# A change to a kernel

A Trainium2 kernel in Tile. Each change is traced through the code before it is run; then its result is given, and at the end why.

## The inputs

From the reference program:

~~~python
D_MODEL = 1024
BATCH = 1
SEQ = 128
DEPTH = 2
DEC_BATCH = 1
DEC_SEQ = 1024
PAST_LEN = 128
GRID_W = 64
RWKV_HEAD = 64
N_RWKV = 4
D_RWKV = N_RWKV * RWKV_HEAD
LORA_W = 64
LORA_A = 64
GN_EPS = 64e-5
MLA_HEADS = 8
MLA_NOPE = 64
MLA_ROPE = 32
MLA_V = 64
D_MLA = MLA_HEADS * MLA_V
Q_RANK = 256
KV_RANK = 128
ROPE_BASE = 10000.0
ROPE_PAIRS_AXIS = MLA_ROPE // 4
SOFTMAX_SCALE = (MLA_NOPE + MLA_ROPE) ** -0.5
Q_BLOCK = 128
LRU_BLOCKS = 4
LRU_BLOCK = 64
D_LRU = LRU_BLOCKS * LRU_BLOCK
CONV_W = 4
CONV_LEFT = 2
LRU_C = 8.0
IN_SIZES = (D_RWKV, D_RWKV, D_RWKV, D_RWKV, Q_RANK, KV_RANK, MLA_ROPE, D_MLA, D_LRU, D_LRU)
D_IN = sum(IN_SIZES)
D_MIX = D_RWKV + D_MLA + D_LRU
ALPHA = (2 * DEPTH) ** 0.25
OUT_INIT = (8 * DEPTH) ** -0.25
LN_EPS = 1e-5
kernel_name = "hybrid_rwkv7_mla_rglru_diffusion_step"
~~~

The reference program's inputs, by name, type and shape:

~~~text
x_prompt: float32 [1, 128, 1024]
x_sample: float32 [1, 1024, 1024]
state_rwkv: float32 [1, 2, 2, 4, 64, 64]
cache_mla_ckv: float32 [1, 2, 128, 128]
cache_mla_krope: float32 [1, 2, 128, 32]
state_lru: float32 [1, 2, 2, 256]
c: float32 [1, 1024]
c_ctx: float32 [1024]
w_mod: float32 [2, 1024, 3072]
b_mod: float32 [2, 3072]
w_in: float32 [2, 1024, 2464]
rw_w0: float32 [2, 2, 256]
rw_w1: float32 [2, 2, 1024, 64]
rw_w2: float32 [2, 2, 64, 256]
rw_a0: float32 [2, 2, 256]
rw_a1: float32 [2, 2, 1024, 64]
rw_a2: float32 [2, 2, 64, 256]
rw_kk: float32 [2, 256]
rw_ka: float32 [2, 256]
rw_rk: float32 [2, 4, 64]
rw_lnx_g: float32 [2, 256]
rw_lnx_b: float32 [2, 256]
mla_qnorm: float32 [2, 256]
mla_wuq: float32 [2, 256, 768]
mla_kvnorm: float32 [2, 128]
mla_wukv: float32 [2, 128, 1024]
lru_conv_w: float32 [2, 4, 256]
lru_conv_b: float32 [2, 256]
lru_wa: float32 [2, 2, 4, 64, 64]
lru_ba: float32 [2, 2, 256]
lru_wx: float32 [2, 2, 4, 64, 64]
lru_bx: float32 [2, 2, 256]
lru_lambda: float32 [2, 2, 256]
w_out: float32 [2, 1024, 1024]
ln_g: float32 [2, 1024]
ln_b: float32 [2, 1024]
~~~

## The kernel

This version passes the check below. Parts that the changes do not touch are left out, as marked.

~~~python
import math
from contextlib import ExitStack
import numpy as np
import concourse.bass as bass
import concourse.tile as tile
from concourse import bass_utils, mybir
from concourse._compat import with_exitstack
F32 = mybir.dt.float32
F32R = mybir.dt.float32r
AF = mybir.ActivationFunctionType
ALU = mybir.AluOpType
AX = mybir.AxisListType
ADD, SUB, MUL, POW, MAX = ALU.add, ALU.subtract, ALU.mult, ALU.pow, ALU.max
L = 2
# ... lines 15 to 17 left out
NT = NS + NP
NTILE = NT // 128
KT = D // 128
BLK = 384
NBLK = NT // BLK
NCH = NT // 64
H = 8
ALPHA = (2 * L) ** 0.25
LN_EPS = 1e-5
RMS_EPS = 1e-6
GN_EPS = 64e-5
SM_SCALE = 96 ** -0.5
LWS = -0.5 * math.exp(-0.5)
# ... lines 31 to 36 stand in the diff
V_CW, V_CB, V_BA, V_BX, V_LAM, V_H0, NV = 41, 49, 51, 55, 59, 63, 67
C_ID, C_MASK, C_RST, C_SEL, C_HALF, C_KCOS, C_KSIN, C_OM, C_BM, NC_ = 0, 128, 384, 640, 642, 644, 788, 932, 940, 944
FT_LW, FT_LA, FT_K, FT_R, FT_G, FT_XL, FT_GL, FT_GM, NFT = 0, 1, 2, 4, 6, 8, 10, 12, 16
@with_exitstack
def hybrid_kernel(ctx: ExitStack, tc: tile.TileContext, x_in, cT_in, kc_in, rope_in, vec_in,
                  bgate_in, lnx_in, lngb_in, kvrow_in, wmod_in, wft_in, wtk_in, w2_in, wuq_in,
                  wukv_in, lruw_in, wout_in, st_in, ckvc_in, krc_in,
                  x_out, st_out, ckv_out, kr_out, lru_out, dbg=None, layers=L):
    nc = tc.nc
    dbg = dbg or {}
    PS = bass.MemoryType.PSUM
    cp = ctx.enter_context(tc.tile_pool(name="cp", bufs=1))
    sb = ctx.enter_context(tc.tile_pool(name="sb", bufs=1))
    dr = ctx.enter_context(tc.tile_pool(name="dr", bufs=1, space=bass.MemoryType.DRAM))
    pp = ctx.enter_context(tc.tile_pool(name="pp", bufs=1, space=PS))
    BUFS = {"t": 10, "rw2": 8, "q": 6, "pe": 4, "ls": 2, "ep": 2, "kp": 5, "mxb": 1, "sm": 6, "smr": 2, "abz": 2}
    WORDS = {"t": 3072, "rw2": 516, "ep": 256}
    uid = [0]
    def T(tag, shape, dt=F32, bufs=None):
        uid[0] += 1
        return sb.tile(shape, dt, name=f"{tag}_{uid[0]}", tag=tag, bufs=bufs or BUFS[tag])
    def shaped(v, shape):
        names = "abcdefg"[:len(shape) - 1]
        if len(names) == 1:
            return v
        return v.rearrange(f"p ({' '.join(names)}) -> p {' '.join(names)}", **dict(zip(names[:-1], shape[1:-1])))
    def W(tag, shape, dt=F32):
        n = int(np.prod(shape[1:]))
        return shaped(T(tag, [128, WORDS.get(tag, 512)], dt)[: shape[0], :n], shape)
    def cut(t, at, shape):
        return shaped(t[: shape[0], at:at + int(np.prod(shape[1:]))], shape)
    PB = {"a": 2, "b": 2, "pv": 1, "cx": 1, "rw": 2}
    def P(tag="a"):
        uid[0] += 1
        return pp.tile([128, 512], F32, name=f"ps_{tag}_{uid[0]}", tag=tag, bufs=PB[tag])
    dma = nc.sync.dma_start
    mm = nc.tensor.matmul
    act = nc.scalar.activation
    vtt, vts, vstt = nc.vector.tensor_tensor, nc.vector.tensor_scalar, nc.vector.scalar_tensor_tensor
    gtt = nc.gpsimd.tensor_tensor
# ... lines 77 to 81 left out
    ident = kc[:, C_ID:C_ID + 128]
    mask = kc[:, C_MASK:C_MASK + 256].rearrange("p (d c) -> p d c", d=2)
    rst = kc[:, C_RST:C_RST + 256]
# ... lines 85 to 106 left out
    def dram(shape, name, bufs=1):
        uid[0] += 1
        return dr.tile(shape, F32, name=f"{name}_{uid[0]}", tag=name, bufs=bufs)
# ... lines 110 to 130 left out
    def adaln(l, ada, n0, n1, tag, half_=None, pt=None):
# ... lines 132 to 169 left out
    def norm_x(l, i):
        st = T("sm", [128, 16])
# ... lines 172 to 178 left out
    def norm_u(l, modT, i, tag="rw2"):
        s = 0 if i < NS // 128 else 1
        for hf, xt in enumerate(xs_[l, i]):
            ps = P("rw")
            for j in range(4):
                nc.tensor.transpose(ps[:, 128 * j:128 * j + 128], xt[:, 128 * j:128 * j + 128], ident)
            uf = W(tag, [128, 4, 128])
            for j in range(4):
                k = 4 * hf + j
                act(uf[:, j, :], ps[:, 128 * j:128 * j + 128], AF.Identity, bias=modT[:, k, s:s + 1], scale=modT[:, 8 + k, s:s + 1])
# ... lines 189 to 195 left out
    for l in range(layers):
        last = l == L - 1
        vec, modT, gate_row = ada
        def vc(base, i=0, n=1):
            return vec[:, base + i:base + i + n]
        hv = sb.tile([128, 24], F32, name=f"hv{l}", tag="hv", bufs=2)
        nc.vector.tensor_scalar(hv[:, 0:8], vec[:, V_W0:V_W0 + 8], 0.5, None, op0=MUL)
        nc.vector.tensor_scalar(hv[:, 8:16], vec[:, V_BA:V_BA + 8], 0.5, None, op0=MUL)
        nc.vector.tensor_scalar(hv[:, 16:18], vec[:, V_KA:V_KA + 2], 0.5, None, op0=MUL)
        kah = hv[:, 16:18]
        omk = hv[:, 18:20]
        nc.vector.tensor_scalar(omk, kah, -1.0, 1.0, op0=MUL, op1=ADD)
        sp = sb.tile([128, 24], F32, name=f"sp{l}", tag="sp", bufs=2)
# ... lines 209 to 211 left out
        vtt(y_, lam, p_, op=ALU.min)
        act(y_, y_, AF.Exp)
        nc.vector.tensor_scalar(z_, y_, 2.0, None, op0=ADD)
        nc.vector.reciprocal(z_, z_)
        vtt(z_, z_, y_, op=MUL)
        vtt(z2, z_, z_, op=MUL)
        nc.vector.memset(m4sp, 1.0 / 17.0)
        for n_ in (15, 13, 11, 9, 7, 5, 3, 1):
            vtt(m4sp, m4sp, z2, op=MUL)
            nc.vector.tensor_scalar(m4sp, m4sp, 1.0 / n_, None, op0=ADD)
        vtt(m4sp, m4sp, z_, op=MUL)
        nc.vector.tensor_scalar(p_, p_, 0.0, -4.0, op0=MAX, op1=MUL)
        vstt(m4sp, m4sp, -8.0, p_, MUL, ADD)
        Ub = {}
        def make_u(i):
            b, bt = divmod(i, 3)
            if b not in Ub:
                Ub[b] = W("t", [128, KT, BLK], F32R), W("t", [128, KT, BLK], F32R)
            cs = slice(128 * bt, 128 * bt + 128)
            for hf, uf in enumerate(ufs[l, i] if (l, i) in ufs else norm_u(l, modT, i)):
# ... lines 232 to 245 stand in the diff
        ckvl = sb.tile([128, 1280], F32R, name=f"ckvl{l}", tag="ckvl", bufs=1)
        kvrow = sb.tile([128, 128], F32, name=f"kvrow{l}", tag="kvrow", bufs=1)
        dma(kvrow, kvrow_in[l:l + 1].to_broadcast([128, 128]))
        raw = W("ls", [128, 128])
        dma(raw, ckvc_in[l])
        nc.scalar.copy(ckvh[:, 0:128], raw)
        vtt(ckvl[:, 0:128], raw, ckvh[:, 0:128], op=SUB)
        def u_tile(i):
            h_, l_ = Ub[i // 3]
            cs = slice(128 * (i % 3), 128 * (i % 3) + 128)
            return [(h_[:, k, cs], l_[:, k, cs], wh[:, k, :], wl[:, k, :]) for k in range(KT)]
        krT_d = dram([32, NKS + 128], "krT_d")
        make_u(ORDER[0])
        for n_, i in enumerate(ORDER):
            for j in ORDER[n_ + 2:n_ + 3]:
                load_x(l, j)
            for j in ORDER[n_ + 1:n_ + 2]:
                make_u(j)
            for j in ORDER[n_ + 2:n_ + 3]:
                norm_x(l, j)
            if n_ == CQ_AT:
                w1 = W("t", [128, KT, 384], F32R), W("t", [128, KT, 384], F32R)
                load_split(*w1, wtk_in[l, :, :, 288:672])
            ps = P("a")
            ts_ = slice(128 * i, 128 * i + 128)
            mm3(ps[:, :288], u_tile(i))
            vt = W("pe", [128, 288])
            nc.scalar.copy(vt, ps[:, :288])
            dma(v_d[ts_].rearrange("t e f c -> t (e f c)"), vt[:, 0:256])
            kr = vt[:, 256:288]
            if i == NTILE - 1:
                dma(kr_out[l], kr)
            kx = kr.rearrange("p (j e) -> p j e", e=2)
            tr = W("ls", [128, 6, 16])
            ko = W("ep", [128, 16, 2])
            vtt(tr[:, 0], kx[:, :, 0], kcos[:, i], op=MUL)
            vtt(tr[:, 1], kx[:, :, 1], ksin[:, i], op=MUL)
            vtt(tr[:, 2], kx[:, :, 0], ksin[:, i], op=MUL)
            vtt(tr[:, 3], kx[:, :, 1], kcos[:, i], op=MUL)
            vtt(ko[:, :, 0], tr[:, 0], tr[:, 1], op=SUB)
            vtt(ko[:, :, 1], tr[:, 2], tr[:, 3], op=ADD)
            pt = P("b")
            nc.tensor.transpose(pt[:32, :128], ko.rearrange("p a b -> p (a b)"), ident)
            kT = W("ls", [32, 128])
            nc.scalar.copy(kT, pt[:32, :128])
            dma(krT_d[:, 128 + 128 * i:256 + 128 * i], kT)
        wh, wl = w1
        wq_t = [T("t", [128, 3072], F32R) for _ in range(2)]
# ... lines 294 to 303 left out
        def queries(b, g):
# ... lines 305 to 314 left out
            else:
# ... lines 316 to 319 left out
                t1, t2 = W("pe", [128, BLK]), W("pe", [128, BLK])
# ... lines 321 to 357 left out
        def lru_conv(f, c0, n, tag):
# ... lines 359 to 368 left out
            for j in range(1, 4):
                vstt(xc, xp[:, j:j + n], vc(V_CW, 2 * j + f), xc, MUL, ADD)
            return xc
        def lru_piece(f, p):
            n = NP if p == 2 else 512
            if p == 0:
                lw_ = W("q", [128, 4, 128])
                dma(lw_, lruw_in[l, f])
                lru[f] = dict(w=lw_, xc=[lru_conv(f, 512 * j, 512, "q") for j in range(2)])
            st = lru[f]
            lw_ = st["w"]
            xcs = [lru_conv(f, NS, NP, "rw2")] * 2 if p == 2 else [st["xc"][p], st["xc"][1 - p]]
            ab = []
            for e in range(2):
                ci = 2 * e + f
                xc = xcs[e]
                pr, pi = P("cx"), P("rw")
                mm(pr[:, :n], lhsT=lw_[:, e, :], rhs=xc, start=True, stop=True)
                mm(pi[:, :n], lhsT=lw_[:, 2 + e, :], rhs=xc, start=True, stop=True)
                tr, a_, q_ = W("rw2", [128, n]), W("rw2", [128, n]), W("rw2", [128, n])
                b_ = W("q" if p == 0 else "rw2", [128, n])
                act(tr, pr[:, :n], AF.Tanh, bias=hv[:, 8 + ci:9 + ci], scale=0.5)
                act(a_, tr, AF.Exp, bias=m4sp[:, ci:ci + 1], scale=m4sp[:, ci:ci + 1])
                act(tr, tr, AF.Tanh, bias=m4sp[:, ci:ci + 1], scale=m4sp[:, ci:ci + 1])
                gtt(q_, a_, a_, op=MUL)
                vstt(q_, q_, 1.0, tr, ADD, MUL)
                act(tr, pi[:, :n], AF.Tanh, bias=hv[:, 12 + ci:13 + ci], scale=0.5)
                vstt(b_, tr, 1.0, xc, ADD, MUL)
                ab.append((a_, b_, q_))
            for a_, b_, q_ in ab:
                act(q_, q_, AF.Sqrt, scale=-0.25)
            for e, (a_, b_, q_) in enumerate(ab):
                ci = 2 * e + f
                vtt(b_, b_, q_, op=MUL)
                h0 = 0.0 if p == 2 else vc(V_H0, ci) if p == 0 else st["h"][e][:, 511:512] if e == 0 else st["h"][e][:, 0:1]
                av, bv = (a_, b_) if e == 0 else (a_[:, ::-1], b_[:, ::-1])
                nc.vector.tensor_tensor_scan(bv, av, bv, h0, op0=MUL, op1=ADD)
            h = [b_ for _, b_, _ in ab]
            if p == 0:
                st["h"] = h
                return
            if p == 2:
                nc.vector.tensor_copy(lru_fin[:, f:f + 1], h[0][:, n - 1:n])
                nc.vector.tensor_copy(lru_fin[:, 2 + f:3 + f], h[1][:, 0:1])
            for c0, hf, hb in ((NS, h[0], h[1]),) if p == 2 else ((0, st["h"][0], h[1]), (512, h[0], st["h"][1])):
                gl = W("rw2", [128, n])
                dma(gl, gate_d[2 + f, :, c0:c0 + n])
                vtt(hf, hf, hb, op=ADD)
# ... lines 417 to 430 stand in the diff
                nt_ = min(3, NFT - n_)
                wh, wl = W("t", [128, KT, 384], F32R), W("t", [128, KT, 384], F32R)
                for q_ in range(nt_):
                    load_split(wh[:, :, 128 * q_:128 * q_ + 128], wl[:, :, 128 * q_:128 * q_ + 128], wft_in[l, order[n_ + q_]])
            o = 128 * (n_ % 3)
# ... lines 436 to 452 stand in the diff
                        i = 3 * j + q_
                        mm(ssk[:, 4 * i + 2 * f:4 * i + 2 * f + 2], lhsT=sq[:, 128 * q_:128 * q_ + 128], rhs=half, start=True, stop=True)
# ... lines 455 to 463 stand in the diff
                        mm(bps[:, 4 * i + 2 * f:4 * i + 2 * f + 2], lhsT=rk[:, 128 * q_:128 * q_ + 128], rhs=half, start=True, stop=True)
                elif FT_XL <= t < FT_XL + 2:
                    nc.scalar.copy(e, ps)
                    dma(xl_d[t - FT_XL, :, bs], e)
                else:
                    gi = t - FT_G if t < FT_XL else (t - FT_GL + 2)
                    act(e, ps, AF.Tanh, scale=0.5)
                    vstt(e, e, 1.0, ps, ADD, MUL)
                    dma(gate_d[gi, :, bs], e)
            if t == FT_R + 1:
                bt_ = T("smr", [128, 2, NTILE, 2])
                nc.vector.tensor_scalar(bt_.rearrange("p e i f -> p (i f) e"), bps[:, :36].rearrange("p (a e) -> p a e", e=2), 0.5, None, op0=MUL)
                for eo in range(2):
                    for q_ in range(2):
                        dma(bon[64 * eo:64 * eo + 64, q_::2, :], bt_[64 * q_:64 * q_ + 64, eo])
                inv = T("smr", [128, 36])
                nc.vector.tensor_scalar(inv, ssk[:, :36], 1e-24, None, op0=MAX)
                gtt(inv, inv, nhalf.to_broadcast([128, 36]), op=POW)
                pt = P("rw")
# ... lines 483 to 506 stand in the diff
        wk = [W("kp", [128, 512], F32R) for _ in range(2)]
        wv = [W("q", [128, 512], F32R) for _ in range(2)]
        for j, (wh_, wl_) in enumerate((wk, wv)):
            raw = W("ls", [128, 512])
            dma(raw, wukv_in[l, :, 512 * j:512 * j + 512])
            nc.scalar.copy(wh_, raw)
            vtt(wl_, raw, wh_, op=SUB)
        wk_h, wk_l = wk
        Vp = W("kp", [128, 512])
        V0, V1 = W("t", [128, 6, 512]), T("t", [128, 3072])
        ktT = [T("t", [128, 3072]) for _ in range(2)]
        kt = [shaped(t_[:, 0:2 * NKS].bitcast(F32R), [128, 2, NKS]) for t_ in ktT]
        def val(i):
            return V0[:, i, :] if i < 6 else V1[:, 512 * (i - 6):512 * (i - 5)] if i < 9 else Vp
        for i in range(10):
            ps = P("a")
            ks = slice(128 * i, 128 * i + 128)
            mm3(ps, [(ckvh[:, ks], ckvl[:, ks], wv[0], wv[1])])
            (nc.vector.tensor_copy if i % 2 else nc.scalar.copy)(val(i), ps)
        ktp = [t_[:, 2 * NKS:2 * NKS + 512].bitcast(F32R) for t_ in ktT]
        one = W("ls", [128, 512])
        nc.vector.memset(one[96:100], 1.0)
        ktz = [(k_[:, e], NKS) for k_ in kt for e in range(2)] + [(k_, 512) for k_ in ktp]
        for n_, (k_, n) in enumerate(ktz):
            nc.gpsimd.memset(k_[96:128, 0:n].bitcast(F32), 0.0)
            if n_ % 2 == 0:
                for o in range(0, n, 384):
                    m = min(384, n - o)
                    nc.gpsimd.tensor_copy(k_[96:100, o:o + m], one[96:100, :m])
        for o, n, src in ((0, 128, krc_in[l]), (128, 512, krT_d[:, 128:640]), (640, 512, krT_d[:, 640:1152]), (NKS, 128, krT_d[:, NKS:NKS + 128])):
            raw = W("pe", [128, 512])
            dma(raw[64:96, :n], src)
            for b in range(2):
                if o < NKS:
                    dh, dl, rr = kt[b][64:96, 0, o:o + n], kt[b][64:96, 1, o:o + n], raw[64:96, :n]
                else:
                    dh, dl = (k_[64:96, 256 * b:256 * b + 256].rearrange("p (h t) -> p h t", h=2) for k_ in ktp)
# ... lines 544 to 551 stand in the diff
        nc.vector.tensor_scalar(lnx, lnx, 0.5, None, op0=MUL)
        N_d = dram([2, 4, 2, 65, 64], "N_d")
        sets = [T("t", [128, 3072]) for _ in range(3)]
        s3, s4, s5 = (T("t", [128, 3072]) for _ in range(3))
        wsets = []
        for i in range(3):
# ... lines 558 to 568 stand in the diff
        U_ = cut(s5, 1792, [128, 16, 16])
        X = cut(s5, 2048, [128, 16, 16])
        XO = cut(s5, 2304, [128, 16, 16])
        Bdc = cut(s5, 2560, [128, 2, 8, 16])
        tmp = s5[:, 2816:2880]
        fl3 = lambda t: t.rearrange("p a b c -> p (a b c)")
# ... lines 575 to 646 stand in the diff
            for eo in range(2):
# ... lines 648 to 659 stand in the diff
                R_ = slice(64 * eo, 64 * eo + 64)
                dst = N_d[0, 0, eo, 0:64, :]
                dma(bass.AP(tensor=dst.tensor, offset=dst.offset, ap=[[64, 64], [2 * 4160, 8], [1, 64]]),
                    abz[R_].rearrange("p d s f t -> p (d s f) t"))
            for d in range(2):
                for eo in range(2):
                    R_ = slice(64 * eo, 64 * eo + 64)
                    gtt(Of[R_, d].rearrange("p a (b c) -> p a b c", b=4), abz[R_, d].rearrange("p s f (b c) -> p (s f) b c", b=4),
                        omask[R_, d, None, :, None].to_broadcast([64, 4, 4, 16]), op=MUL)
            for d in range(2):
                src = N_d[d, 0, 0, 0:1, 0:1]
                dma(U_[96 * d:96 * d + 32], bass.AP(tensor=src.tensor, offset=src.offset, ap=[[1040, 32], [64, 16], [1, 16]]))
# ... lines 672 to 674 left out
            for t in range(15, 0, -1):
                n = 16 - t
                tv = tmp[0:64, 0:t * n].rearrange("p (a b) -> p a b", a=t)
                vtt(tv, U_[0:64, 0:t, t:t + 1].to_broadcast([64, t, n]), X[0:64, t:t + 1, t:16].to_broadcast([64, t, n]), op=MUL)
                vtt(X[0:64, 0:t, t:16], X[0:64, 0:t, t:16], tv, op=ADD)
            nc.scalar.copy(XO[0:32], X[0:32])
            nc.vector.tensor_copy(flat(XO)[32:64], flat(X)[32:64, ::-1])
            nc.scalar.copy(XO[64:96], X[0:32].rearrange("p a b -> p b a"))
            nc.vector.tensor_copy(XO[96:128], X[32:64, ::-1, ::-1].rearrange("p a b -> p b a"))
            X_d = dram([2, 2, 4, 2, 64, 16], "X_d", 2)
            dma(X_d.rearrange("o d a e i j -> (o d a e i j)").rearrange("(p x) -> p x", p=128), flat(XO))
            for eo in range(2):
                dma(Bdc[64 * eo:64 * eo + 64], X_d[:, :, :, eo].rearrange("o d a i j -> i o (d a) j"))
            for o, t_, ttt in ((1, BdT, vtt), (0, Bd, gtt)):
                ttt(t_.rearrange("p d a (b j) -> p (d a) b j", b=4), Bdc[:, o, :, None, :].to_broadcast([128, 8, 4, 16]),
                    bmask[:, None, :, None].to_broadcast([128, 8, 4, 16]), op=MUL)
            def product(lhsT, rhs):
# ... lines 692 to 701 stand in the diff
            vtt(fl3(Y1), fl3(product(HT, Bd)), fl3(Bd), op=ADD)
            vtt(fl3(Y2), fl3(product(HT, Y1)), fl3(Bd), op=ADD)
            vtt(tt.rearrange("p d s f t -> p (d s f t)"), fl3(product(HT, Y2)), fl3(Bd), op=ADD)
        half_ = lambda eo: slice(64 * eo, 64 * eo + 64)
        def load_v(w, s, sv):
            f_, b_ = w["fc"][s], w["bc"][s]
            lo, hi = min(f_, b_), max(f_, b_)
            for eo in range(2):
                src = v_d[64 * lo:64 * lo + 1, eo]
                dma(sv[half_(1 - eo), eo].rearrange("p d f v -> p d (f v)"),
                    bass.AP(tensor=src.tensor, offset=src.offset, ap=[[256, 64], [64 * 256 * (hi - lo), 2], [1, 128]]))
            return w, s, sv if f_ < b_ else sv[:, :, ::-1]
        def set_state(st, ST):
            sv = st[2]
            nc.scalar.copy(sv[0:64, 0], ST[0:64])
            nc.scalar.copy(sv[64:128, 1], ST[64:128])
# ... lines 718 to 724 stand in the diff
            at = (s, 1 - s)
            v4 = lambda t: t.rearrange("p (d f v) -> p d f v", d=2, f=2)
            pR, pY = v4(pX[:, 0:256]), v4(pX[:, 256:512])
            if s:
                pR, pY = pY, pR
# ... lines 730 to 741 stand in the diff
                for eo in range(2):
                    h_ = half_(eo)
                    mm(pS[h_, d, f, :], lhsT=tt[h_, d, at[d], f, :], rhs=rs[h_, d, f, :], start=True, stop=True)
            nc.vector.tensor_copy(sv[0:64, 0], pS[0:64])
            nc.scalar.copy(sv[64:128, 1], pS[64:128])
            for d, f in units:
                for eo in range(2):
# ... lines 749 to 755 stand in the diff
                for eo in range(2):
                    h_ = half_(eo)
                    mm(pR[h_, d, f, :], lhsT=abr[h_, d, at[d], f, :], rhs=sv[h_, eo, d, f, :], start=True, stop=True)
            vtt(ys, pR, ys, op=ADD)
            dst = yr_d[0, w["fc"][s], 0:1, 0:1]
            dma(bass.AP(tensor=dst.tensor, offset=dst.offset, ap=[[128, 128], [128 * 128 * (NCH + w["bc"][s] - w["fc"][s]), 2], [1, 128]]),
                ys.rearrange("p d f v -> p d (f v)"))
            return SN
        def group_norm(c0, n):
            g = 2 * n
            y, y1 = W("rw2", [128, n, 128]), W("rw2", [128, n, 128])
            dma(y, yr_d[0, c0:c0 + n].rearrange("c p f -> p c f"))
            dma(y1, yr_d[1, c0:c0 + n].rearrange("c p f -> p c f"))
            vtt(y, y, y1, op=ADD)
            st = T("gst", [128, 8, 6], bufs=1)
            mv = T("gmv", [128, 8, 2], bufs=1)
            rs = T("smr", [128, 16])
            yv = y.rearrange("p c (f v) -> p (c f) v", f=2)
            for i_ in range(g):
                nc.vector.bn_stats(st[:, i_], yv[:, i_])
            for i_ in range(g):
                nc.vector.bn_aggr(mv[:, i_], st[:, i_:i_ + 1])
            rsqrt(rs[:, 0:g], mv[:, 0:g, 1], g, GN_EPS, "smr")
            for i_ in range(g):
                vts(yv[:, i_], yv[:, i_], mv[:, i_, 0:1], rs[:, i_:i_ + 1], op0=SUB, op1=MUL)
            y4 = y.rearrange("p c (f v) -> p c f v", f=2)
            vtt(y4, y4, lnx[:, 0, None].to_broadcast([128, n, 2, 64]), op=MUL)
            gtt(y4, y4, lnx[:, 1, None].to_broadcast([128, n, 2, 64]), op=ADD)
            vt = W("rw2", [128, n, 128])
# ... lines 785 to 787 left out
            gtt(vt8, vt8, bon[:, c0:c0 + n].rearrange("p c f -> p (c f)")[:, :, None].to_broadcast([128, g, 64]), op=MUL)
            vtt(yv, yv, vt8, op=ADD)
            for f in range(2):
                pt = P("rw")
                ptv = pt.rearrange("p (c e t) -> p c e t", c=4, e=2)
                for c in range(n):
                    nc.tensor.transpose(pt[0:64, 128 * c:128 * c + 128], y4[:, c, f], ident)
                gt = W("rw2", [128, n, 64])
                dma(gt.rearrange("p c t -> p (c t)"), gate_d[f, :, 64 * c0:64 * (c0 + n)])
                for eo in range(2):
                    R_ = slice(64 * eo, 64 * eo + 64)
                    vtt(gt[R_], ptv[0:64, 0:n, eo], gt[R_], op=MUL)
# ... lines 800 to 802 left out
        STp = new_state()
        nc.vector.memset(STp, 0.0)
        STs = new_state()
        dma(STs, st_in[l])
# ... lines 807 to 809 left out
        steps = {0: load_v(wsets[0], 0, svs[0])}
        set_state(steps[0], STp)
        invert(wsets[0])
        prep(1)
        for i in range(9):
            for s in range(2):
                q = 2 * i + s
                nxt = None
# ... lines 818 to 829 stand in the diff
                invert(wsets[(i + 1) % 3])
            if i == 6:
                group_norm(16, 2)
                group_norm(4, 4)
                group_norm(8, 4)
            if i == 7:
                group_norm(2, 2)
                group_norm(12, 2)
        if dbg.get("stop") == "rwkv":
            continue
        def keys(h):
            b = h % 2
            hs = slice(64 * h, 64 * h + 64)
            for o in range(0, NKS, 384):
                ps = P("a")
                mm3(ps[0:64, :384], [(wk_h[:, hs], wk_l[:, hs], ckvh[:, o:o + 384], ckvl[:, o:o + 384])])
                dh, dl = (kt[b][0:64, e, o:o + 384] for e in range(2))
                nc.scalar.copy(dh, ps[0:64, :384])
                vtt(dl, ps[0:64, :384], dh, op=SUB)
        def prompt_keys(g):
            ps = P("a")
            for j in range(4):
                hs = slice(64 * (4 * g + j), 64 * (4 * g + j) + 64)
                mm3(ps[0:64, 128 * j:128 * j + 128], [(wk_h[:, hs], wk_l[:, hs], ckvh[:, NKS:], ckvl[:, NKS:])])
            nc.scalar.copy(ktp[0][0:64], ps[0:64])
            vtt(ktp[1][0:64], ps[0:64], ktp[0][0:64], op=SUB)
        qs_ = [(W("q", [128, 512], F32R), W("q", [128, 512], F32R)) for _ in range(3)]
        for pair in qs_:
            for t_ in pair:
                nc.gpsimd.memset(t_[96:128].bitcast(F32), 0.0)
        def prep_unit(u):
            h, q0 = u["h"], u["q0"]
            qh, qo = qs_[u["i"] % 3]
            ql = qo[0:96].bitcast(F32)
            for d_, r0, n in ((qn_d, 0, 64), (qr_d, 64, 32)):
                if q0 < NS:
                    dma(ql[r0:r0 + n], d_[n * h:n * h + n, q0:q0 + 512])
                else:
                    dma(ql[r0:r0 + n].rearrange("p (h t) -> p h t", h=4), d_[n * h:n * (h + 4), q0:].rearrange("(h p) t -> p h t", h=4))
            nc.scalar.copy(qh[0:96], ql)
            gtt(qo[0:96], ql, qh[0:96], op=SUB)
            mx = T("sm", [128, 16])
            m1 = T("sm", [128, 16])
            if q0 < NS:
                for qt in range(4):
                    qc = qh[0:96, 128 * qt:128 * qt + 128]
                    p0, p1 = P("b"), P("b")
# ... lines 877 to 883 left out
                for qt in range(4):
                    cs = slice(128 * qt, 128 * qt + 128)
# ... lines 886 to 888 left out
            else:
                ps = P("b")
                for qt in range(4):
                    cs = slice(128 * qt, 128 * qt + 128)
# ... lines 893 to 899 left out
        def attend(u):
            h, q0, qh, qo = (u[n] for n in ("h", "q0", "qh", "qo"))
# ... lines 902 to 908 left out
            ls = None
            for j in range(nkt):
# ... lines 911 to 921 left out
                if ls is None:
                    ls = pe
                else:
                    sum_ = W("ls", [128, 512]) if j == 1 else ls
                    gtt(sum_, ls, pe, op=ADD)
                    ls = sum_
            o_ = W("ep", [128, 256])
            nc.scalar.copy(o_, pv[:, 0:256])
            pl = P("b")
# ... lines 931 to 956 left out
        for at, h in PROMPT_AT:
# ... lines 958 to 969 left out
        for i, u in enumerate(us):
            if i + 2 < len(us):
                prepare(i + 2)
            k_ = len(ada_todo) // (len(us) - i) + (len(ada_todo) % (len(us) - i) > 0)
# ... lines 974 to 1004 left out
        for n_, i in enumerate(ORDER):
# ... lines 1006 to 1024 left out
            st = T("sm", [128, 16])
# ... lines 1026 to 1075 left out
def _layout(x_prompt, x_sample, state_rwkv, cache_mla_ckv, cache_mla_krope, state_lru, c, c_ctx,
# ... lines 1077 to 1079 left out
    A = np.asarray
    C = np.ascontiguousarray
# ... lines 1082 to 1100 left out
    w2 = C(np.stack([A(rw_w2).reshape(L, 128, 256), A(rw_a2).reshape(L, 128, 256)], 2))
# ... lines 1102 to 1113 left out
    st = A(state_rwkv)[0].reshape(L, 2, 2, 2, 64, 64)
    st = C(st.transpose(0, 3, 5, 1, 2, 4).reshape(L, 128, 2, 2, 64))
# ... lines 1116 to 1126 left out
_OUTS = [(NT, D), (L, 128, 2, 2, 64), (L, 128, 128), (L, 128, 32), (L, 128, 4)]
def kernel(**inputs):
# ... lines 1129 to 1139 left out
    x, st, ckv, kr, lru = (np.asarray(r.results[0][f"out_{i}_dram"]) for i in range(len(_OUTS)))
    st = st.reshape(L, 2, 64, 2, 2, 64).transpose(0, 3, 4, 1, 5, 2).reshape(1, L, 2, 4, 64, 64)
    lru = lru.reshape(L, 128, 2, 2).transpose(0, 2, 3, 1).reshape(1, L, 2, 256)
    return (x[NS:][None], x[:NS][None], np.ascontiguousarray(st), ckv[None], kr[None], np.ascontiguousarray(lru))
~~~

## The check

Each version is built for the chip and then run in the instruction-level simulator with its race detector on. The run must end, and the outputs must be finite and agree with the reference within bounds. A version can fail by a data race, a semaphore race, a deadlock, NaN or inf, wrong values, a read of memory that it has not written, or a refusal by the build. The simulator fills memory that was never written with NaN and refuses most reads of bytes that still belong to an earlier tile. Tile gives a tile its slot at its first write; tiles of one tag take their slots in the order in which the code first writes them, while other ready work may be reordered; a deadlock over slots is found when the kernel is built.

## Change 1, to the kernel above

~~~diff
--- before.py
+++ after.py
@@ -31,6 +31,8 @@
 NKS = 128 + NS
 CQ_AT = 4
 ORDER = (2,3,8,4,5,6,1,0,7)
+LRU_AT = 4
+RW_AT = {9: (8, 0,), 10: (7, 1,), 11: (6, 2,), 12: (5, 3,), 13: (4,)}
 PROMPT_AT = ((0, 0), (9, 4))
 XW = 1154
 V_BM, V_W0, V_A0, V_KK, V_KA, V_RK, V_QN, V_KVN = 0, 24, 28, 32, 34, 36, 38, 40
@@ -232,14 +234,19 @@
                 hi = Ub[b][0][:, 4 * hf:4 * hf + 4, cs]
                 nc.vector.tensor_copy(hi, uf)
                 gtt(Ub[b][1][:, 4 * hf:4 * hf + 4, cs], uf, hi, op=SUB)
-        rkk_d = dram([NCH, 128, 3, 2, 64], "rkk_d")
-        hid_d = dram([NCH, 128, 2, 64], "hid_d")
+        rk_d = dram([NTILE, 128, 2, 2, 128], "rk_d")
+        hid_d = dram([NTILE, 128, 2, 128], "hid_d")
+        zr_d = dram([2, NTILE, 128, 2, 2, 2, 64], "zr_d")
+        bk_d = dram([2, NTILE, 128, 2, 2, 2, 64], "bk_d")
         v_d = dram([NT, 2, 2, 64], "v_d")
         gate_d = dram([8, 128, NT], "gate_d")
         xl_d = dram([2, 128, NT], "xl_d")
         qn_d, qr_d = dram([H * 64, NT], "qn_d"), dram([H * 32, NT], "qr_d")
         yT_d = dram([NTILE, 128, KT, 128], "yT_d")
         yr_d = dram([2, NCH, 128, 128], "yr_d")
+        wcs = sb.tile([128, 2, NCH, 2], F32, name=f"wcs{l}", tag="wcs", bufs=1)
+        w2 = sb.tile([128, 2, 256], F32, name=f"w2_{l}", tag="w2", bufs=1)
+        dma(w2, w2_in[l])
         bon = sb.tile([128, NCH, 2], F32, name=f"bon{l}", tag="bon", bufs=1)
         wh, wl = w1
         ckvh = sb.tile([128, 1280], F32R, name=f"ckvh{l}", tag="ckvh", bufs=1)
@@ -417,14 +424,68 @@
                 vstt(hf, hf, 0.5, gl, MUL, MUL)
                 i0 = c0 // 128
                 dma(yT_d[i0:i0 + n // 128, :, 6 + f, :].rearrange("i p t -> p i t"), hf.rearrange("p (i t) -> p i t", t=128))
+        inv_d = dram([NTILE, 2, 2, 128], "inv_d")
+        def rwkv_tile(i):
+            D4 = [128, 2, 2, 128]
+            fl = lambda t: t.rearrange("p d f t -> p (d f t)")
+            both = lambda t: t[:, None].to_broadcast(D4)
+            rk, ibn = W("rw2", D4), W("rw2", D4)
+            dma(rk, rk_d[i])
+            r_, k_, ib, nkk = rk[:, 0], rk[:, 1], ibn[:, 0], ibn[:, 1]
+            for eo in range(2):
+                src = inv_d[i, 0, eo, 0:1]
+                dma(ib[64 * eo:64 * eo + 64], bass.AP(tensor=src.tensor, offset=src.offset, ap=[[0, 64], [256, 2], [1, 128]]))
+            hid = T("hid", [128, 2, 128], bufs=1)
+            dma(hid, hid_d[i])
+            for f in range(2):
+                vstt(nkk[:, f], k_[:, f], vc(V_KK, f), ib[:, f], MUL, MUL)
+            tw, ta = W("rw2", D4), W("rw2", D4)
+            for d, tag in enumerate(("cx", "rw")):
+                ps = shaped(P(tag), D4)
+                rows = slice(64 * d, 64 * d + 64)
+                for a in range(2):
+                    for f in range(2):
+                        mm(ps[:, a, f], lhsT=w2[rows, a, 128 * f:128 * f + 128], rhs=hid[rows, a], start=True, stop=True)
+                for a, t_ in enumerate((tw, ta)):
+                    for f in range(2):
+                        b_ = 4 * a + 2 * d + f
+                        act(t_[:, d, f], ps[:, a, f], AF.Tanh, bias=hv[:, b_:b_ + 1], scale=0.5)
+            lw_, Lc = tw, W("rw2", D4)
+            nc.vector.tensor_scalar(fl(lw_), fl(tw), LWS, LWS, op0=MUL, op1=ADD)
+            f1 = lambda t, d: t[:, d].rearrange("p f t -> p (f t)")
+            nc.vector.tensor_tensor_scan(f1(Lc, 0), rst, f1(lw_, 0), 0.0, op0=MUL, op1=ADD)
+            nc.vector.tensor_tensor_scan(f1(Lc, 1)[:, ::-1], rst, f1(lw_, 1)[:, ::-1], 0.0, op0=MUL, op1=ADD)
+            eLx, eL, eLm = W("rw2", D4), lw_, Lc
+            gtt(fl(eLx), fl(Lc), fl(lw_), op=SUB)
+            act(fl(eLx), fl(eLx), AF.Exp)
+            act(fl(eL), fl(Lc), AF.Exp)
+            act(fl(eLm), fl(Lc), AF.Exp, scale=-1.0)
+            q0, q1 = (0, 0) if i == NTILE - 1 else (2 + 2 * i, 16 - 2 * i)
+            nc.vector.tensor_copy(wcs[:, 0, q0:q0 + 2].rearrange("p q f -> p f q"), eL[:, 0, :, 63::64])
+            nc.vector.tensor_copy(wcs[:, 1, q1:q1 + 2].rearrange("p q f -> p f q"), eL[:, 1, :, 64::-64])
+            kx = W("rw2", D4)
+            for f in range(2):
+                vts(kx[:, :, f], ta[:, :, f], kah[:, f:f + 1], omk[:, f:f + 1], op0=MUL, op1=ADD)
+            vtt(kx, kx, both(k_), op=MUL)
+            vstt(ta, ta, 1.0, both(nkk), ADD, MUL)
+            ch = lambda t: t.rearrange("p f (c t) -> p (f c) t", c=2)
+            for d in range(2):
+                zr, bk = W("abz", [128, 2, 2, 2, 64]), W("ls", [128, 2, 2, 2, 64])
+                at = lambda t, x: t[:, :, :, x].rearrange("p f c t -> p (f c) t")
+                gtt(at(zr, 0), ch(nkk), ch(eLx[:, d]), op=MUL)
+                gtt(at(zr, 1), ch(r_), ch(eL[:, d]), op=MUL)
+                vstt(at(bk, 0), ch(ta[:, d]), -0.5, ch(eLm[:, d]), MUL, MUL)
+                vtt(at(bk, 1), ch(kx[:, d]), ch(eLm[:, d]), op=MUL)
+                for t_, t_d in ((zr, zr_d), (bk, bk_d)):
+                    dma(t_d[d, i], t_)
         ada_todo = [(l, ada, n, h_) for n in range(8, 12) for h_ in range(2)] if l == 0 else []
         if l + 1 < layers:
             ada = adaln_begin(l + 1)
             ada_todo += [(l + 1, ada, n, h_) for n in range(12) for h_ in range(2)]
         ssk = P("b")
         bps = P("pv")
-        c6 = lambda t: t.rearrange("p (c t) -> p c t", c=6)
-        order = [FT_XL, FT_XL + 1, FT_K, FT_K + 1, FT_R, FT_R + 1, FT_GL, FT_GL + 1, FT_LW, FT_LA, FT_G, FT_G + 1,
+        c3 = lambda t: t.rearrange("p (i t) -> p i t", i=3)
+        order = [FT_XL, FT_XL + 1, FT_GL, FT_GL + 1, FT_K, FT_K + 1, FT_R, FT_R + 1, FT_LW, FT_LA, FT_G, FT_G + 1,
                  FT_GM, FT_GM + 1, FT_GM + 2, FT_GM + 3]
         for n_, t in enumerate(order):
             if n_ % 3 == 0:
@@ -436,17 +497,17 @@
             for j in range(NBLK):
                 ps = P("a")
                 bs = slice(BLK * j, BLK * j + BLK)
-                cs = slice(6 * j, 6 * j + 6)
+                is_ = slice(3 * j, 3 * j + 3)
                 mm3(ps[:, :BLK], [(wh[:, k, o:o + 128], wl[:, k, o:o + 128], Ub[j][0][:, k, :], Ub[j][1][:, k, :]) for k in range(KT)])
                 ps = ps[:, :BLK]
                 e = W("pe", [128, BLK])
                 if t in (FT_LW, FT_LA):
                     act(e, ps, AF.Tanh if t == FT_LW else AF.Copy)
-                    dma(hid_d[cs, :, t - FT_LW, :].rearrange("c p t -> p c t"), c6(e))
+                    dma(hid_d[is_, :, t - FT_LW, :].rearrange("i p t -> p i t"), c3(e))
                 elif FT_K <= t < FT_K + 2:
                     f = t - FT_K
                     nc.scalar.copy(e, ps)
-                    dma(rkk_d[cs, :, 1, f, :].rearrange("c p t -> p c t"), c6(e))
+                    dma(rk_d[is_, :, 1, f, :].rearrange("i p t -> p i t"), c3(e))
                     sq = W("ls", [128, BLK])
                     act(sq, ps, AF.Square, scale=vc(V_KK, f))
                     for q_ in range(3):
@@ -455,9 +516,9 @@
                 elif FT_R <= t < FT_R + 2:
                     f = t - FT_R
                     nc.scalar.copy(e, ps)
-                    dma(rkk_d[cs, :, 0, f, :].rearrange("c p t -> p c t"), c6(e))
+                    dma(rk_d[is_, :, 0, f, :].rearrange("i p t -> p i t"), c3(e))
                     rk = W("ls", [128, BLK])
-                    dma(c6(rk), rkk_d[cs, :, 1, f, :].rearrange("c p t -> p c t"))
+                    dma(c3(rk), rk_d[is_, :, 1, f, :].rearrange("i p t -> p i t"))
                     vstt(rk, ps, vc(V_RK, f), rk, MUL, MUL)
                     for q_ in range(3):
                         i = 3 * j + q_
@@ -483,24 +544,14 @@
                 nc.tensor.transpose(pt[:36, :128], inv, ident)
                 iv = W("ls", [36, 128])
                 nc.scalar.mul(iv, pt[:36, :128], -1.0)
-                inv_d = dram([NTILE, 2, 2, 128], "inv_d")
                 dma(inv_d.rearrange("i f e t -> (i f e) t"), iv)
-                for f in range(2):
-                    for jj in range(NBLK):
-                        ib = W("rw2", [128, 3, 128])
-                        for eo in range(2):
-                            src = inv_d[3 * jj:3 * jj + 3, f, eo, :]
-                            dma(ib[64 * eo:64 * eo + 64], bass.AP(tensor=src.tensor, offset=src.offset,
-                                                                  ap=[[0, 64], [512, 3], [1, 128]]))
-                        e = W("rw2", [128, BLK])
-                        dma(c6(e), rkk_d[6 * jj:6 * jj + 6, :, 1, f, :].rearrange("c p t -> p c t"))
-                        vstt(e, e, vc(V_KK, f), ib.rearrange("p a b -> p (a b)"), MUL, MUL)
-                        dma(rkk_d[6 * jj:6 * jj + 6, :, 2, f, :].rearrange("c p t -> p c t"), c6(e))
             for l_, a_, n, h_ in ada_todo[:1] if n_ >= 0 else []:
                 adaln(l_, a_, n, n + 1, "kp", h_, "rw")
             ada_todo = ada_todo[1:] if n_ >= 0 else ada_todo
-            if 8 <= n_ < 14:
-                lru_piece(*divmod(n_ - 8, 3))
+            if LRU_AT <= n_ < LRU_AT + 6:
+                lru_piece(*divmod(n_ - LRU_AT, 3))
+            for i in RW_AT.get(n_, ()):
+                rwkv_tile(i)
         dma(lru_out[l], lru_fin)
         if dbg.get("stop") == "win":
             continue
@@ -544,8 +595,6 @@
                     rr = raw[64:96, None, :n].to_broadcast([32, 2, n])
                 nc.scalar.copy(dh, rr)
                 vtt(dl, rr, dh, op=SUB)
-        w2 = sb.tile([128, 2, 256], F32, name=f"w2_{l}", tag="w2", bufs=1)
-        dma(w2, w2_in[l])
         lnx = sb.tile([128, 2, 2, 64], F32, name=f"lnx{l}", tag="lnx", bufs=1)
         for eo in range(2):
             dma(lnx[64 * eo:64 * eo + 64], lnx_in[l, eo:eo + 1].rearrange("o a b c -> o (a b c)").to_broadcast([64, 256]))
@@ -558,11 +607,9 @@
             wsets.append(dict(
                 ezr=cut(sets[i], 0, [128, 2, 2, 2, 2, 2, 64]),
                 bkt=cut(sets[i], 2048, [128, 2, 2, 2, 2, 64]),
+                bk=cut(s4, 1024 * i, [128, 2, 2, 2, 2, 64]),
                 abr=cut(s3, 1024 * i, [128, 2, 2, 2, 64]),
                 tt=cut(s3, 1024 * i + 512, [128, 2, 2, 2, 64])))
-        rkk = cut(s4, 0, [128, 2, 2, 3, 2, 64])
-        bk = cut(s4, 1536, [128, 2, 2, 2, 3, 64])
-        hid = cut(s5, 0, [128, 2, 2, 64])
         svs = [cut(s5, 256 + 512 * i, [128, 2, 2, 2, 64]) for i in range(2)]
         U8 = [128, 2, 4, 64]
         Of, Bd, BdT, HT = cut(s5, 1280, U8), cut(V1, 1536, U8), cut(V1, 2048, U8), cut(V1, 2560, U8)
@@ -575,72 +622,34 @@
         flat = lambda t: t.rearrange("p a b -> p (a b)")
         def prep_window(w, fc, bc):
             w.update(fc=fc, bc=bc)
-            ezr, bkt, abr = w["ezr"], w["bkt"], w["abr"]
+            ezr, bk, bkt, abr = w["ezr"], w["bk"], w["bkt"], w["abr"]
             abz = w["abz"] = W("abz", [128, 2, 2, 2, 64])
-            for d, c in ((0, fc[0]), (1, bc[1])):
-                dma(rkk[:, d].rearrange("p s a b c -> p s (a b c)"), rkk_d[c:c + 2].rearrange("s p a b c -> p s (a b c)"))
-                dma(hid[64 * d:64 * d + 64].rearrange("p s a t -> p s (a t)"), hid_d[c:c + 2, 64 * d:64 * d + 64].rearrange("s p a t -> p s (a t)"))
-            S8 = [128, 2, 2, 2, 64]
-            tw, ta = W("rw2", S8), W("rw2", S8)
-            for d in range(2):
-                pl = P("rw")
-                plv = pl.rearrange("p (a s f t) -> p a s f t", a=2, s=2, f=2)
-                rows = slice(64 * d, 64 * d + 64)
-                for a in range(2):
+            def load(dst, src_d, p0, n):
+                f_, b_ = fc[0] // 2, bc[0] // 2
+                src = src_d[0, f_, p0:p0 + 1, 0, 0, 0, 0:1]
+                dma(dst.rearrange("p d f s z t -> p d (f s z t)"),
+                    bass.AP(tensor=src.tensor, offset=src.offset, ap=[[512, n], [128 * 512 * (NTILE + b_ - f_), 2], [1, 512]]))
+            load(bk, bk_d, 0, 128)
+            for eo in range(2):
+                load(ezr[64 * eo:64 * eo + 64, eo], zr_d, 64 * eo, 64)
+            bkf = bk.rearrange("p d f s z t -> p d f s (z t)")
+            B_, Q_ = slice(0, 64), slice(64, 128)
+            for s in range(2):
+                pas = [P("rw").rearrange("p (d f c) -> p d f c", d=2, f=2) for _ in range(2)]
+                for d in range(2):
                     for f in range(2):
-                        mm(plv[:, a, :, f, :], lhsT=w2[rows, a, 128 * f:128 * f + 128], rhs=hid[rows, :, a, :], start=True, stop=True)
-                for f in range(2):
-                    act(tw[:, d, :, f, :], plv[:, 0, :, f, :], AF.Tanh, bias=hv[:, 2 * d + f:2 * d + f + 1], scale=0.5)
-                    act(ta[:, d, :, f, :], plv[:, 1, :, f, :], AF.Tanh, bias=hv[:, 4 + 2 * d + f:5 + 2 * d + f], scale=0.5)
-            fl = lambda t: t.rearrange("p d s f t -> p (d s f t)")
-            f2 = lambda t: t.rearrange("p d s f t -> p d (s f t)")
-            f4 = lambda t: t.rearrange("p d s f t -> p (d s) f t")
-            f8 = lambda t: t.rearrange("p d s f t -> p (d s f) t")
-            lw_, Lc = tw, W("rw2", S8)
-            nc.vector.tensor_scalar(fl(lw_), fl(tw), LWS, LWS, op0=MUL, op1=ADD)
-            nc.vector.tensor_tensor_scan(f2(Lc)[:, 0], rst, f2(lw_)[:, 0], 0.0, op0=MUL, op1=ADD)
-            nc.vector.tensor_tensor_scan(f2(Lc)[:, 1, ::-1], rst, f2(lw_)[:, 1, ::-1], 0.0, op0=MUL, op1=ADD)
-            eLx, eL, eLm = W("rw2", S8), lw_, Lc
-            gtt(fl(eLx), fl(Lc), fl(lw_), op=SUB)
-            act(fl(eLx), fl(eLx), AF.Exp)
-            act(fl(eL), fl(Lc), AF.Exp)
-            act(fl(eLm), fl(Lc), AF.Exp, scale=-1.0)
-            wc = w["wc"] = T("wc", [128, 2, 2, 2], bufs=4)
-            nc.vector.tensor_copy(wc[:, 0], eL[:, 0, :, :, 63])
-            nc.vector.tensor_copy(wc[:, 1], eL[:, 1, ::-1, :, 0])
-            r4, k4, nkk4 = (rkk[:, :, :, i].rearrange("p d s f t -> p (d s) f t") for i in range(3))
-            kx = W("rw2", S8)
-            for f in range(2):
-                act(f4(kx)[:, :, f, :], f4(ta)[:, :, f, :], AF.Identity, scale=kah[:, f:f + 1], bias=omk[:, f:f + 1])
-            vtt(f4(kx), f4(kx), k4, op=MUL)
-            t1 = ta
-            vstt(t1.rearrange("p d s f t -> p (d s) (f t)"), t1.rearrange("p d s f t -> p (d s) (f t)"), 1.0,
-                 nkk4.rearrange("p a f t -> p a (f t)"), ADD, MUL)
-            bk8 = bk.rearrange("p d s f o t -> p (d s f) o t")
-            vstt(bk8[:, :, 1, :], f8(t1), -0.5, f8(eLm), MUL, MUL)
-            for eo in range(2):
-                R_ = slice(64 * eo, 64 * eo + 64)
-                ez = ezr[R_, eo].rearrange("p d s f z t -> p (d s) f z t")
-                vtt(ez[:, :, :, 0, :], nkk4[R_], f4(eLx)[R_], op=MUL)
-                gtt(ez[:, :, :, 1, :], r4[R_], f4(eL)[R_], op=MUL)
-                vtt(bk8[R_, :, 2 - 2 * eo, :], f8(kx)[R_], f8(eLm)[R_], op=MUL)
-            bkf = bk.rearrange("p d s f o t -> p d s f (o t)")
-            for s in range(2):
-                for eo in range(2):
-                    pa = P("rw")
+                        for eo in range(2):
+                            R_ = slice(64 * eo, 64 * eo + 64)
+                            mm(pas[eo][:, d, f, :], lhsT=bkf[R_, d, f, s], rhs=ezr[R_, eo, d, f, s].rearrange("p z t -> p (z t)"),
+                               start=True, stop=True)
+                for eo, pav in enumerate(pas):
                     R_ = slice(64 * eo, 64 * eo + 64)
                     K_ = slice(64 * (1 - eo), 64 * (1 - eo) + 64)
-                    o = 64 * (1 - eo)
-                    pav = pa.rearrange("p (d f c) -> p d f c", d=2, f=2)
                     for d in range(2):
-                        for f in range(2):
-                            mm(pav[:, d, f, :], lhsT=bkf[R_, d, s, f, o:o + 128], rhs=ezr[R_, eo, d, s, f].rearrange("p z t -> p (z t)"),
-                               start=True, stop=True)
-                    for d in range(2):
-                        vtt(ezr[K_, eo, d, s].rearrange("p f z t -> p f (z t)"), pav[K_, d],
-                            mask[K_, d, None, :].to_broadcast([64, 2, 128]), op=MUL)
-                    nc.scalar.copy(abz[R_, :, s], pav[R_, :, :, 0:64])
-                    nc.scalar.copy(abr[R_, :, s], pav[R_, :, :, 64:128])
+                        vtt(ezr[K_, eo, d, :, s].rearrange("p f z t -> p f (z t)"), pav[Q_, d],
+                            mask[Q_, d, None, :].to_broadcast([64, 2, 128]), op=MUL)
+                    nc.scalar.copy(abz[R_, :, s], pav[B_, :, :, 0:64])
+                    nc.scalar.copy(abr[R_, :, s], pav[B_, :, :, 64:128])
             for d in range(2):
                 v_ = abr[:, d].rearrange("p s f t -> p (s f) t")
                 gtt(v_, v_, mask[:, d, None, 64:128].to_broadcast([128, 4, 64]), op=MUL)
@@ -648,12 +657,15 @@
                 pb = P("rw")
                 pbv = pb.rearrange("p (d s f k) -> p d s f k", d=2, s=2, f=2)
                 R_ = slice(64 * eo, 64 * eo + 64)
-                o = 64 * (1 - eo)
                 for d in range(2):
                     for s in range(2):
                         for f in range(2):
-                            nc.tensor.transpose(pbv[:, d, s, f, :], bkf[R_, d, s, f, o:o + 128], ident[R_, R_])
-                nc.scalar.copy(bkt[:, eo], pbv)
+                            nc.tensor.transpose(pbv[:, d, s, f, :], bkf[R_, d, f, s], ident[R_, R_])
+                if eo == 0:
+                    nc.scalar.copy(bkt[:, eo], pbv)
+                else:
+                    nc.scalar.copy(bkt[B_, eo], pbv[Q_])
+                    nc.vector.tensor_copy(bkt[Q_, eo], pbv[B_])
         def invert(w):
             abz, tt = w["abz"], w["tt"]
             for eo in range(2):
@@ -692,10 +704,11 @@
                 ps = P("rw")
                 pv_ = ps.rearrange("p (d a t) -> p d a t", d=2, a=4)
                 for d in range(2):
-                    for a in range(4):
+                    for a_ in (0, 2):
                         for eo in range(2):
-                            R_ = slice(64 * eo, 64 * eo + 64)
-                            mm(pv_[R_, d, a], lhsT=lhsT[R_, d, a], rhs=rhs[R_, d, a], start=True, stop=True)
+                            for a in (a_, a_ + 1):
+                                R_ = slice(64 * eo, 64 * eo + 64)
+                                mm(pv_[R_, d, a], lhsT=lhsT[R_, d, a], rhs=rhs[R_, d, a], start=True, stop=True)
                 return pv_
             nc.scalar.copy(HT, product(Of, BdT))
             Y1, Y2 = Of, BdT
@@ -718,7 +731,7 @@
         def new_state():
             return T("st", [128, 2, 2, 64], bufs=3)
         pX = P("cx")
-        def chain(st, ST, nxt):
+        def chain(q, st, ST, nxt):
             w, s, sv = st
             ezr, bkt, abr, tt = w["ezr"], w["bkt"], w["abr"], w["tt"]
             units = [(d, f) for d in range(2) for f in range(2)]
@@ -730,12 +743,12 @@
             pS, pN = pR, pY
             for d, f in units:
                 for eo in range(2):
-                    mm(pR[half_(eo), d, f, :], lhsT=ezr[:, eo, d, at[d], f, 0, :], rhs=sv[:, eo, d, f, :], start=True, stop=True)
+                    mm(pR[half_(eo), d, f, :], lhsT=ezr[:, eo, d, f, at[d], 0, :], rhs=sv[:, eo, d, f, :], start=True, stop=True)
             rs = T("rs", [128, 2, 2, 64], bufs=1)
             nc.vector.tensor_copy(rs, pR)
             for d, f in units:
                 for eo in range(2):
-                    mm(pY[half_(eo), d, f, :], lhsT=ezr[:, eo, d, at[d], f, 1, :], rhs=sv[:, eo, d, f, :], start=True, stop=True)
+                    mm(pY[half_(eo), d, f, :], lhsT=ezr[:, eo, d, f, at[d], 1, :], rhs=sv[:, eo, d, f, :], start=True, stop=True)
             ys = T("ys", [128, 2, 2, 64], bufs=2)
             nc.scalar.copy(ys, pY)
             for d, f in units:
@@ -749,7 +762,7 @@
                     mm(pN[half_(eo), d, f, :], lhsT=bkt[:, eo, d, at[d], f, :], rhs=sv[:, eo, d, f, :], start=True, stop=True)
             SN = new_state()
             vtt(SN, pN, ST, op=ADD)
-            vtt(SN, SN, w["wc"][:, :, s, :, None].to_broadcast([128, 2, 2, 64]), op=MUL)
+            vtt(SN, SN, wcs[:, :, q, :, None].to_broadcast([128, 2, 2, 64]), op=MUL)
             if nxt is not None:
                 set_state(nxt, SN)
             for d, f in units:
@@ -818,12 +831,12 @@
                 if q < 17:
                     nxt = steps[q + 1] = load_v(wsets[(q + 1) // 2 % 3], (q + 1) % 2, svs[(q + 1) % 2])
                 if i == 0:
-                    STp = chain(steps[q], STp, nxt if s == 0 else None)
+                    STp = chain(q, steps[q], STp, nxt if s == 0 else None)
                     if s == 1:
                         dma(st_out[l], STp)
                         set_state(nxt, STs)
                 else:
-                    STs = chain(steps[q], STs, nxt)
+                    STs = chain(q, steps[q], STs, nxt)
             if i + 2 < 9:
                 prep(i + 2)
             if i + 1 < 9:
~~~

### Trace

1. Hunks, in order.
 - Constants `LRU_AT`, `RW_AT`.
 - DRAM: `rkk_d` and the old `hid_d` become `rk_d`, `hid_d`, `zr_d`, `bk_d`. SBUF: `wcs` is new and `w2` moves to the layer's start.
 - `rwkv_tile(i)`: tags rw2 (7 tiles), hid, abz, ls; PSUM cx and rw; `inv_d` is allocated earlier.
 - `order` permuted; `c6` becomes `c3`; stores go per tile of 128 tokens; the -kk loop is removed; new call schedule.
 - `w2` load removed from its late place. `wsets`: `bk` is per window in s4; `rkk` and `hid` views removed.
 - `prep_window`: loads zr and bk by DMA, two rw banks per s, crossed half copies.
 - `product`: matmul order. `chain`: new index order in `ezr`, and `wcs[:, :, q]`.

2. Does every producer precede `rwkv_tile`? Positions in `order`: XL 0,1; GL 2,3; K 4,5; R 6,7; LW 8; LA 9. The first call is at n_=9, after the body for FT_LA. `inv_d` is written at t == FT_R + 1, n_=7. `w2` and `hv` are written at the layer's start. `RW_AT` gives 8,0 / 7,1 / 6,2 / 5,3 / 4, which is nine distinct tiles, NTILE = 9. Nothing is read early.

3. Does the LRU part still see its data? `LRU_AT <= n_ < LRU_AT + 6` covers 4..9, with divmod 0..5 giving f 0,1 and p 0..2. It reads `gate_d[2 + f]`, stored for FT_GL at positions 2 and 3, and `xl_d` stored at 0 and 1. Both come before position 4.

4. DRAM indices. `rk_d[is_, :, 1, f, :]` for j=0 covers tiles 0..2, j=1 covers 3..5, j=2 covers 6..8; e as 3×128 matches. `rk_d[i]` reads [128,2,2,128] into `rk`, with r at 0 and k at 1, as stored. For `inv_d[i, 0, eo]`, the f stride is 2·128 = 256, and the pattern has `[256, 2]`. This equals the layout "(i f e) t".

5. First matmuls. Each d has its own bank: d=0 uses rows 0-63 into cx, d=1 uses rows 64-127 into rw. Two row tiles meeting in one bank is the PSUM hazard the Trainium skill's PSUM page names; here they have separate banks. Bias index 4a+2d+f gives 0..7, equal to the old `2 * d + f` and `4 + 2 * d + f`.

6. Scan. `f1(Lc, 0)` is 256 columns as (f, chunk, 64). The old form was (s, f, 64), so resets every 64 columns fit both. Reversed views reset at the same places. `gtt(fl(eLx), fl(Lc), fl(lw_))` reads lw before `act(fl(eL)...)` overwrites the same tile; Tile tracks that reuse. The last use of Lc, `eLm`, comes in place after eL has read it.

7. Decay column by step. Forward: `63::64` gives times 63 and 127. Backward: `64::-64` gives 64, then 0, the ends of the reversed chunks 1 and 0. Tile 8 goes to q 0,1. Tile 0: forward q 2,3, backward 16,17. Tile 4: 10,11 and 8,9. Tile 7: 16,17 and 2,3. Window i uses forward tile i-1 and backward tile 8-i: 2+2(i-1) = 2i and 16-2(8-i) = 2i. These agree for all 18 q, and all 36 (d, q) columns are written.

8. Slots. `rwkv_tile` opens rk, ibn, tw, ta, Lc, eLx, kx, seven rw2 tiles against eight. The next tile's rk takes the eighth and its ibn waits for a release needing only the older tile's own work. hid has one slot, released after its matmuls. zr and bk rotate through two slots each. No cycle appears. W shapes are 512 words, under 516 for rw2.

9. Operand forms. `vstt(ta, ta, 1.0, both(nkk), ADD, MUL)` has three free dimensions with a zero step on d. The removed line folded the same operation to "p (d s) (f t)". Could scalar_tensor_tensor be limited to two free dimensions? The Trainium skill does not say. (f t) is contiguous in nkk, so the pattern collapses to [0,2],[1,256] and ta to 512; whether the builder collapses it is not visible. This stays as a build risk. The vstt calls on `at(bk, 0)` with `ch(...)` have two. Here f stride 256 and c stride 128 merge, and in `ch` 128 and 64 merge.

10. `load`. A DRAM partition row of zr_d is 2·2·2·64 = 512 words, a tile 128·512, a direction NTILE·128·512. The step `128 * 512 * (NTILE + b_ - f_)` for window 1 (tiles 0 and 7) is 16 tiles: d=1, tile 7. For the last window (7,0) it is 2 tiles from tile 7: 9, that is d=1 tile 0. The prompt gives 9 from tile 8, which is 17. The `prep` lines that set fc and bc are left out; the old loads at `fc[0]` and `bc[1]` with c:c+2 imply pairs, and both members of an aligned pair divide to one tile.

11. Views. bk is 1024 words at 0, 1024, 2048 of s4, exactly 3072. ezr is 2048 words plus bkt 1024. ezr's R_ halves are filled by the two zr loads and its K_ halves by the masked products, so each partition of each eo slot is written before `chain` reads all 128.

12. The crossed halves at eo=1. The old lhsT took `o=0`, giving columns (k, b); now it is always (b, k). So b lies in PSUM 0-63 and k in 64-127. `ezr[K_]` with K_=0:64 takes `pav[Q_]`, and abz[64:128] takes `pav[B_]`, both right. Mask changes from mask[K_] to mask[Q_], halves 0 and 1. Could they differ? The old code masked the same k block with half 1 for eo=0 and half 0 for eo=1, so the halves must be equal. The SBUF input mask and the PSUM input both start at 64; only one SBUF tensor input exists, so the two-quadrant Vector hang does not apply.

13. bkt at eo=1. The transpose gives b in 0-63, k in 64-127; `bkt[B_, eo]` takes `pbv[Q_]` (k, facing v in sv's 0-63) and `bkt[Q_, eo]` takes b. This equals the old order. ScalarE and VectorE read one bank, which the Trainium skill's PSUM page calls a collision if simultaneous, but Tile serialises same-bank accesses by two engines.

14. `pas` uses both rw slots: eo=0 (rows 0-63) in one bank, eo=1 (rows 64-127) in the other, first-written in that order. s=1 waits for the copies of s=0, which need nothing later. In `product` all 16 (d, a, eo) outputs still occur; each eo keeps its own 64 output partitions, so no quadrant is shared between row tiles.

15. `chain`: `ezr[:, eo, d, f, at[d], 0, :]` fits the new (d, f, s, z) order. bkt, abr and tt keep (d, s, f), as their writers do.

16. Space: hid 1024 B and wcs 288 B come in, wc 128 B goes. Growth is near 1.2 KiB, and the total cannot be formed from the printed lines.

17. Weighing: no ordering or value fault remains. The riskiest new access is the crossed eo=1 data, closed by `bkt[B_, eo], pbv[Q_]` matching sv. What is left is a build refusal over the 4-D vstt or over space. The forecast is that the version passes.

Verdict before the run: it passes the check (chance of passing: 77 in 100).

### Result

The version passed the check.

## Why change 1 passed

A near version produced NaN or inf:

~~~text
NonfiniteError: hid_d_55_310 has 16384 nan elements, 50%
~~~

From that version to this one (the hunks that bear on the fault; 4 others are left out):

~~~diff
--- before.py
+++ after.py
@@ -32,6 +32,6 @@
 CQ_AT = 4
 ORDER = (2,3,8,4,5,6,1,0,7)
-LRU_AT = 8
-RW_AT = {8: (8,), 9: (0,), 10: (7,), 11: (1,), 12: (6,), 13: (2,), 14: (5,), 15: (3, 4)}
+LRU_AT = 4
+RW_AT = {9: (8, 0,), 10: (7, 1,), 11: (6, 2,), 12: (5, 3,), 13: (4,)}
 PROMPT_AT = ((0, 0), (9, 4))
 XW = 1154
~~~

The easiest place to break is the call schedule. `rwkv_tile(i)` loads the whole of `hid_d[i]`, and that block has two writers: `FT_LW` fills index 0 and `FT_LA` fills index 1, through `dma(hid_d[is_, :, t - FT_LW, :]...)`. In `order` they stand at positions 8 and 9. Calls come after the body of the same `n_`, so the first safe call is at `n_` = 9. `RW_AT = {9: (8, 0,), ...}` begins exactly there; `rk_d` (positions 4 to 7), `inv_d` (written at 7), `w2` and `hv` are earlier still.

The near version had `RW_AT = {8: (8,), ...}`. Its first call, for tile 8, read `hid_d[8]` after `FT_LW` and before `FT_LA`. One tile is 128 · 2 · 128 = 32768 elements. The `FT_LA` half is 128 · 128 = 16384, which is the message's "16384 nan elements, 50%". The message names `hid_d` but not the reading instruction; that it is the load `dma(hid, hid_d[i])` is likely, and the count fits it.

The deciding rule is program order. A read placed before the write has no producer to wait for, so no dependency can repair it. This comes from the code, and the NaN in unwritten memory comes from the checker. On a chip the half would hold whatever the DRAM held before (not run).

The trace in hindsight. The forecast was right. Step 2 decided it: it put `FT_LA` at 9 and the first call "at n_=9, after the body for FT_LA".

Step 13 is false where it says "ScalarE and VectorE read one bank, which the Trainium skill's PSUM page calls a collision if simultaneous". The two copies read `pbv[Q_]` (partitions 64-127) and `pbv[B_]` (0-63). These are different quadrants of one bank, which that page measured as running clean.

The pass settles the build doubts of steps 9 and 16: the three-dimensional `vstt` with a zero step and the added space were accepted. Step 10 rested on the left-out `prep` lines, and step 12 inferred equal mask halves from the old code; the run agrees with both.

To carry over. When calls are placed in a producer loop by position, find every writer of each buffer that the callee reads whole, and check that the first call stands after the last of them. Here one DRAM block was filled half at position 8 and half at position 9.
